# Transformer block with latent attention, a gated delta-rule branch and an MLP

A Trainium2 kernel in Tile, and a series of changes to it. Each change is traced through the code, then its result is given.

The kernel streams packed weight pieces through `raw`, `whi` and `wlo` buffers and multiplies them on the TensorE against activations held as a rounded high part and a remainder. Each `Group` accumulates into PSUM banks, mostly of `psA`, and is emptied by an `evac` function, while generators on four lanes (`L_MLA`, `L_CONV`, `L_SOLVE`, `L_TURN`) are woven between the matmuls to do norms, convolutions, attention and the triangular solve. Large tiles share the 23 slots of tag `b4`, smaller ones the 16 slots of tag `b2`, and side work uses the four `psB` banks. Tile orders every dependence, and `InOrder` and `tc.keep_in_program_order` also hold chosen instructions of one engine to the order of the code. Layout changes go through PE transposes or through a 32×32 DVE transpose and a round trip in DRAM.

## The inputs

The reference program's inputs, by name, type and shape:

~~~text
x: float32 [1, 256, 2048]
p: float32 [1, 1, 256, 256]
positions: int32 [1, 256]
mix_norm: float32 [1, 2048]
w_in: float32 [1, 2048, 10320]
conv_w: float32 [1, 4, 3072]
dt_bias: float32 [1, 8]
a_log: float32 [1, 8]
dn_out_norm: float32 [1, 128]
ckv_norm: float32 [1, 512]
w_kv_up: float32 [1, 512, 2048]
q_nope_norm: float32 [1, 128]
q_rope_norm: float32 [1, 64]
k_nope_norm: float32 [1, 128]
k_rope_norm: float32 [1, 64]
w_branch_a: float32 [1, 1024, 2048]
w_branch_b: float32 [1, 1024, 2048]
w_out: float32 [1, 2048, 2048]
mlp_norm: float32 [1, 2048]
w_mlp_up: float32 [1, 2048, 8192]
w_mlp_down: float32 [1, 8192, 2048]
ple_norm: float32 [1, 2048]
w_ple_gate: float32 [1, 2048, 2048]
w_ple: float32 [1, 256, 2048]
~~~

## The kernel

This version passes the check below. Parts that the changes do not touch are left out, as marked.

~~~python
from contextlib import ExitStack
import numpy as np
import concourse.bass as bass
import concourse.tile as tile
from concourse import mybir
from concourse._compat import with_exitstack
F32 = mybir.dt.float32
F32R = mybir.dt.float32r
I32 = mybir.dt.int32
AF = mybir.ActivationFunctionType
ALU = mybir.AluOpType
AX = mybir.AxisListType
PSUM = bass.MemoryType.PSUM
P = 128
T = 256
NT = 2
D = 2048
KD = D // P
EPS = 1e-6
HD = 128
NH = 8
ROPE = 64
QW = 192
SCALE = float(QW) ** -0.5
BIG = 1.0e30
C_K = 1024
C_V = 2048
C_Z = 3072
C_B = 4096
C_MQ = 4112
C_CKV = 5648
C_KR = 6160
C_GA = 6224
C_GB = 8272
BASE = 32
LEVELS = (32, 64)
STRIP = 8
NPIECE = 5
NSPIN = 10
SKEW = 64
PAD = 80
def _round12(v):
    m, e = np.frexp(v)
    return np.ldexp(np.round(m * 4096.0) / 4096.0, e)
# ... lines 45 to 48 left out
    def put(name, a):
        nonlocal n
        a = np.broadcast_to(np.asarray(a, np.float32), (P, a.shape[-1]))
        at[name] = (n, n + a.shape[-1])
        n += a.shape[-1]
        cols.append(a)
# ... lines 55 to 80 left out
CST, AT = _constants()
ROWS = (("mlp_norm", 16), ("ple_norm", 16), ("ckv_norm", 4),
        ("dn_out_norm", 1), ("q_nope_norm", 1), ("k_nope_norm", 1))
GCOL, NROWS = {}, 0
# ... lines 85 to 87 left out
P_CONV = NROWS
P_HW = P_CONV + 96
P_RG = P_HW + 16
P_POS = P_RG + 2 * ROPE
NPAR = P_POS + NT
XG = 2 * T
def _parameters(v):
    by_p = lambda a: np.ascontiguousarray(np.asarray(a, np.float32).reshape(-1, P).T)
    every = lambda a: np.broadcast_to(np.asarray(a, np.float32).reshape(1, -1), (P, a.size))
    cols = [by_p(v[name][0]) for name, _ in ROWS]
    cols.append(by_p(v["conv_w"][0]))
    cols += [every(v["a_log"][0]), every(v["dt_bias"][0]), every(v["q_rope_norm"][0]), every(v["k_rope_norm"][0])]
    pos = np.ascontiguousarray(np.asarray(v["positions"][0], np.int32).reshape(NT, P).T)
    cols.append(pos.view(np.float32))
    return np.ascontiguousarray(np.concatenate(cols, axis=1))
def _by_feature(a, nk):
    return np.ascontiguousarray(np.asarray(a, np.float32).T.reshape(nk, P, T).transpose(1, 0, 2))
def _packed_weights(steps, v):
    out = []
    for srcs, k in steps:
        out.append(np.concatenate([v[name][0][r0 + k * P : r0 + (k + 2) * P, c0 : c0 + n].reshape(2, P, n)
                                   for name, r0, c0, n in srcs], axis=2).transpose(1, 0, 2).reshape(-1))
    return np.ascontiguousarray(np.concatenate(out), np.float32)
class InOrder:
    def __init__(self, tc, engine):
        self.tc, self.engine, self.on = tc, engine, True
    def __getattr__(self, name):
        f = getattr(self.engine, name)
        def call(*args, **kwargs):
            i = f(*args, **kwargs)
            return self.tc.keep_in_program_order(i) if self.on else i
        return call
@with_exitstack
def hybrid_block(ctx: ExitStack, tc: tile.TileContext, a, dbg=None):
    nc = tc.nc
    dbg = dbg or {}
    act, dve, pe = InOrder(tc, nc.scalar), InOrder(tc, nc.vector), nc.tensor
    x, out = a["x"], a["out"]
    PLAN = a["plan"]
    cpool = ctx.enter_context(tc.tile_pool(name="cpool", bufs=1))
    wpool = ctx.enter_context(tc.tile_pool(name="wpool", bufs=1))
    lpool = ctx.enter_context(tc.tile_pool(name="lpool", bufs=1))
    tiny = ctx.enter_context(tc.tile_pool(name="tiny", bufs=2))
    dpool = ctx.enter_context(tc.tile_pool(name="dpool", bufs=2, space=bass.MemoryType.DRAM))
    psA = ctx.enter_context(tc.tile_pool(name="psA", bufs=4, space=PSUM))
    psB = ctx.enter_context(tc.tile_pool(name="psB", bufs=4, space=PSUM))
    RAW_BUFS, SPLIT_BUFS, AHEAD, BIG_BUFS, EARLY, CARRY, QUERIES = 5, 4, 3, 23, 8, 15, 15
    def big(name, dt=F32, shape=(P, 1024)):
        return lpool.tile(list(shape), dt, tag="b4", name=name, bufs=BIG_BUFS)
    def bank(name):
        return psB.tile([P, 512], F32, tag="ms", name=name)
    def acc(name):
        return psA.tile([P, 512], F32, tag="mm", name=name)
    def small(n, name, dt=F32):
        return tiny.tile([P, n], dt, tag=f"t{name}", name=name, bufs=1 if n == 64 else 2)
    def dump(name, ap):
        if name in dbg:
            nc.sync.dma_start(dbg[name], ap)
    def load_x(n, eng):
        t = big(f"x{n}", shape=(P, NT, 512))
        eng.dma_start(t, x[:, n * 512 : (n + 1) * 512].rearrange("(b p) d -> p b d", p=P))
        return t
    first_x = big("first_x", shape=(P, XG + KD))
    nc.scalar.dma_start(first_x, a["xT0"])
    x_pair = [first_x[:, :XG].rearrange("p (k t) -> p k t", k=2)] + [None] * 7
    x_quad = [None] * 4
    def load_xT(j):
        if x_quad[j // 2] is None:
            x_quad[j // 2] = big(f"xT{j // 2}", shape=(P, 4, T))
        x_pair[j] = x_quad[j // 2][:, 2 * (j % 2) : 2 * (j % 2) + 2, :]
        nc.sync.dma_start(x_pair[j], a["xT"][:, 2 * j : 2 * j + 2, :])
    cst = cpool.tile([P, CST.shape[1]], F32, name="cst")
    par = cpool.tile([P, NPAR], F32, name="par")
    warm = cpool.tile([P, 2], F32, name="warm")
    dve.memset(warm, 0.0)
    act.copy(warm[:, 0:1], warm[:, 1:2])
    spin = big("spin", shape=(P, 512))
    nc.gpsimd.memset(spin, 0.0)
    ones = cpool.tile([P, 2], F32, name="ones")
    nc.gpsimd.memset(ones, 1.0)
    idle = bank("idle")
    for _ in range(NSPIN):
        pe.matmul(idle, spin[:, :P].bitcast(F32R), spin.bitcast(F32R), start=True, stop=True)
    def C(name):
        lo, hi = AT[name]
        return cst[:, lo:hi]
# ... lines 174 to 178 left out
    def load_rest():
        tc.keep_in_program_order(nc.sync.dma_start(par, a["par"]))
        yield
        tc.keep_in_program_order(nc.sync.dma_start(cst, a["cst"]))
        yield
    def gain(name, k=0):
        if name == "mix_norm":
            return first_x[:, XG + k : XG + k + 1]
        c = GCOL[name] + k
        return par[:, c : c + 1]
    def rsqrt(src, n, mul, add, name, post=None, both=False):
        v = small(n, f"{name}v")
        dve.tensor_scalar(v, src, float(mul), float(add), ALU.mult, ALU.add)
# ... lines 192 to 207 left out
    def split(hi, lo, src):
        act.copy(hi, src)
        dve.tensor_tensor(lo, src, hi.bitcast(F32), ALU.subtract)
    class Acts:
        def __init__(self, name, nk, pool=None):
            self.name, self.pool = name, pool
            self.tiles = [None] * (nk // 2)
            self.ready = set()
        def alloc(self, n):
            t = (self.pool or big)(f"{self.name}{n}", F32R, (P, 2, 2, T))
            self.tiles[n] = t
            return t[:, :, 0, :], t[:, :, 1, :]
        def both(self, k):
            return self.tiles[k // 2][:, k % 2].rearrange("p a t -> p (a t)")
        def at(self, k, part, tb):
            return self.tiles[k // 2][:, k % 2, part, tb * P : (tb + 1) * P]
        def fill(self, k0, src, scales=None):
            yield
            for j in range(src.shape[2] // (2 * P)):
                hi, lo = self.alloc(k0 // 2 + j)
                tp = bank(f"tp_{self.name}{k0 + 2 * j}_")
                for k in range(2):
                    for tb in range(NT):
                        pe.transpose(
                            tp[:, k * T + tb * P : k * T + (tb + 1) * P],
                            src[:, tb, (2 * j + k) * P : (2 * j + k + 1) * P],
                            ident,
                        )
                tp = tp.rearrange("p (k t) -> p k t", k=2)
                if scales is None:
                    split(hi, lo, tp)
                else:
                    for k in range(2):
                        act.activation(hi[:, k, :], tp[:, k, :], AF.Copy, scale=scales[2 * j + k])
                    for k in range(2):
                        dve.scalar_tensor_tensor(lo[:, k, :], tp[:, k, :], scales[2 * j + k],
                                                 hi[:, k, :].bitcast(F32), ALU.mult, ALU.subtract)
                self.ready.update((k0 + 2 * j, k0 + 2 * j + 1))
                if j % 2 or 2 * j + 2 >= src.shape[2] // P:
                    yield
        def carry(self, k0):
            return Carry(self, k0)
    class Carry:
        def __init__(self, acts, k0):
            self.acts, self.k0, self.name = acts, k0, f"{acts.name}{k0}_"
            self.sq = big(f"sq_{self.name}", shape=(P, NT, 4, P))
            self.there = dpool.tile([NT, P, 4, P], F32, tag="there_sq", name=f"out_{self.name}")
        def turn(self, tb, src):
            tc.keep_in_program_order(
                nc.vector.transpose(self.sq[:, tb].rearrange("p j (k c) -> p k j c", k=4),
                                    src.rearrange("p (k j c) -> p k j c", k=4, j=4)))
            nc.gpsimd.dma_start(self.there[tb], self.sq[:, tb])
        def fetch(self, scales=None):
            land = big(f"land_{self.name}", shape=(P, 4 * NT, 4, 32))
            for j in range(4):
                nc.gpsimd.dma_start(land[32 * j : 32 * j + 32].rearrange("p q k c -> p q (k c)"),
                                    self.there[:, :, j, :].rearrange("b (i r) x -> r (b i) x", i=4))
            return self.landed(land, scales, clock[0] + CARRY)
        def landed(self, land, scales, due):
            acts, k0 = self.acts, self.k0
            while clock[0] < due:
                yield False
            for j in range(2):
                hi, lo = acts.alloc(k0 // 2 + j)
                act.on = dve.on = True
                for k in range(2):
                    v = land[:, :, 2 * j + k, :]
                    h = hi[:, k, :].rearrange("p (b c) -> p b c", c=32)
                    l = lo[:, k, :].rearrange("p (b c) -> p b c", c=32)
                    if scales is None:
                        split(h, l, v)
                    else:
                        s = scales[2 * j + k]
                        act.activation(h, v, AF.Copy, scale=s)
                        dve.scalar_tensor_tensor(l, v, s, h.bitcast(F32), ALU.mult, ALU.subtract)
                act.on = dve.on = False
                acts.ready.update((k0 + 2 * j, k0 + 2 * j + 1))
                yield
    bind = lambda f, *args: (lambda *more: f(*args, *more))
    class Lane:
        def __init__(self):
            self.work, self.last, self.gap = [], -9, 2
        def add(self, *gens):
            self.work.extend(gens)
        def step(self):
            while self.work:
                try:
                    return next(self.work[0]) is not False
                except StopIteration:
                    self.work.pop(0)
            return False
    lanes = [Lane() for _ in range(4)]
    L_MLA, L_CONV, L_SOLVE, L_TURN = lanes
    clock = [0, 0]
    def weave(force=False):
        clock[0] += 1
        for i in range(len(lanes)):
            n = (clock[1] + i) % len(lanes)
            if (force or clock[0] - lanes[n].last >= lanes[n].gap) and lanes[n].step():
                lanes[n].last = clock[0]
                clock[1] = n + 1
                return True
        return False
    def until(cond):
        stuck = 0
        while not cond():
            stuck = 0 if weave(True) else stuck + 1
            if stuck > 40:
                raise RuntimeError("side work cannot go on")
    class Group:
        room = None
        def __init__(self, acts, w, c0, n, nk, evac, before=None, w2=None, turned=None, r0=0):
            self.acts, self.n, self.nk, self.srcs = acts, n, nk, w2 or [(w, r0, c0, n)]
            self.evac, self.before, self.turned = evac, before, turned
            self.mate, self.mated, self.ps = None, False, None
        def pair(self, other, room=None):
            self.mate, other.mated, other.room = other, True, room
    def stream(groups):
# ... lines 326 to 338 left out
        def load(i):
            n = steps[i][0].n
            t = wpool.tile([P, 2, 512], F32, tag="raw", name=f"raw{i}", bufs=RAW_BUFS)
# ... lines 342 to 348 left out
        def cut(i):
            n = steps[i][0].n
            t = raws.pop(i)[:, :, :n]
            hi = wpool.tile([P, 2, 512], F32R, tag="whi", name=f"whi{i}", bufs=SPLIT_BUFS)
            room = wpool.tile([P, 1024 + 2 * SKEW], F32R, tag="wlo", name=f"wlo{i}", bufs=SPLIT_BUFS)
# ... lines 354 to 430 left out
    def squares(src, dst, name):
        junk = tiny.tile([P, 512], F32, tag="junk", name=f"junk_{name}", bufs=1)
        act.activation(junk, src, AF.Square, accum_out=dst)
    def total_rsqrt(ss, name):
        tot = small(NT, f"{name}t")
        dve.tensor_reduce(tot, ss, AX.X, ALU.add)
        return rsqrt(tot, NT, 1.0 / D, EPS, name)
    hT = Acts("hT", KD)
    rx = cpool.tile([P, NT], F32, name="rx")
    rxc = [rx[:, tb : tb + 1] for tb in range(NT)]
    done = set()
    def scaled(j, k):
        hi, lo = hT.alloc(j) if k == 0 else (hT.tiles[j][:, :, 0, :], hT.tiles[j][:, :, 1, :])
        act.activation(hi[:, k, :], x_pair[j][:, k, :], AF.Copy, scale=gain("mix_norm", 2 * j + k))
        dve.scalar_tensor_tensor(lo[:, k, :], x_pair[j][:, k, :], gain("mix_norm", 2 * j + k),
                                 hi[:, k, :].bitcast(F32), ALU.mult, ALU.subtract)
# ... lines 447 to 482 left out
    mpool = mix.enter_context(tc.tile_pool(name="mpool", bufs=1))
    def mid(name, dt=F32, shape=(P, 512), tag="b2", bufs=16):
        return mpool.tile(list(shape), dt, tag=tag, name=name, bufs=bufs)
    trig = cpool.tile([P, 2, NT, 32], F32, name="trig")
# ... lines 487 to 522 left out
    def rope(dst, src, tb, nh, name):
        cos = trig[:, 0, tb, :].unsqueeze(1).to_broadcast([P, nh, 32])
        sin = trig[:, 1, tb, :].unsqueeze(1).to_broadcast([P, nh, 32])
        x1, x2 = src[:, :, 0:32], src[:, :, 32:64]
        t1 = mid(f"rt1{name}", shape=(P, nh, 32), tag="ropet", bufs=4)
        t2 = mid(f"rt2{name}", shape=(P, nh, 32), tag="ropet", bufs=4)
        dve.tensor_tensor(t1, x1, cos, ALU.mult)
        dve.tensor_tensor(t2, x2, sin, ALU.mult)
        dve.tensor_tensor(dst[:, :, 0:32], t1, t2, ALU.subtract)
        t3 = mid(f"rt3{name}", shape=(P, nh, 32), tag="ropet", bufs=4)
        t4 = mid(f"rt4{name}", shape=(P, nh, 32), tag="ropet", bufs=4)
        dve.tensor_tensor(t3, x2, cos, ALU.mult)
        dve.tensor_tensor(t4, x1, sin, ALU.mult)
        dve.tensor_tensor(dst[:, :, 32:64], t3, t4, ALU.add)
    cT = Acts("cT", 4)
    krT = cpool.tile([P, T], F32, name="krT")
    nc.gpsimd.memset(krT[ROPE:, :], 0.0)
    ab = cpool.tile([P, NT, 16], F32, name="ab")
# ... lines 541 to 545 left out
        def work():
            ss = small(NT, "ckvs")
            for tb in range(NT):
                squares(t[:, tb, :], ss[:, tb : tb + 1], f"ckv{tb}")
            yield
            r = rsqrt(ss, NT, 1.0 / 512, EPS, "rckv")
            for tb in range(NT):
                dve.tensor_scalar(t[:, tb, :], t[:, tb, :], r[:, tb : tb + 1], None, ALU.mult)
            yield
            yield from cT.fill(0, t, [gain("ckv_norm", k) for k in range(4)])
# ... lines 556 to 561 left out
        def work():
            yield from rotary_tables()
            ss = small(NT, "krs")
            for tb in range(NT):
                squares_n(kr[:, tb, :], ss[:, tb : tb + 1], ROPE, f"kr{tb}")
            r = rsqrt(ss, NT, 1.0 / ROPE, EPS, "rkr")
            yield
            kd = mid("krd", shape=(P, NT, ROPE), tag="krd", bufs=1)
            for tb in range(NT):
                dve.scalar_tensor_tensor(kr[:, tb, :], kr[:, tb, :], r[:, tb : tb + 1],
                                               rg[:, 1, :], ALU.mult, ALU.mult)
                rope(kd[:, tb, :].unsqueeze(1), kr[:, tb, :].unsqueeze(1), tb, 1, f"k{tb}")
            yield
            yield
            tp = bank("tp_kr")
            for tb in range(NT):
                pe.transpose(tp[:ROPE, tb * P : (tb + 1) * P], kd[:, tb, :], ident)
            dve.tensor_copy(krT[:ROPE, :], tp[:ROPE, :T])
            mla["kr"] = True
            yield
# ... lines 582 to 584 left out
    def squares_n(src, dst, n, name):
        junk = tiny.tile([P, 512], F32, tag="junk", name=f"junk_{name}", bufs=1)
        act.activation(junk[:, :n], src, AF.Square, accum_out=dst)
    def queries(g, q, rot):
        sq = big(f"sq_q{g}", shape=(P, NT, 6, 64))
        there = dpool.tile([NT, P, 6, 64], F32, tag="there_q", name=f"out_q{g}")
        for tb in range(NT):
            for c0, nj, src in ((0, 4, q[:, tb, :, 0:HD]), (4, 2, rot[:, tb])):
                tc.keep_in_program_order(
                    nc.vector.transpose(sq[:, tb, c0 : c0 + nj].rearrange("p j (e c) -> p e j c", e=2),
                                        src.rearrange("p e (j c) -> p e j c", c=32)))
            nc.gpsimd.dma_start(there[tb], sq[:, tb])
        land, qr = mid(f"land_q{g}", shape=(P, 4 * NT, 2, 32)), mid(f"qrT{g}")
        nc.gpsimd.memset(qr[ROPE:, :], 0.0)
        for j in range(4):
            nc.gpsimd.dma_start(land[32 * j : 32 * j + 32].rearrange("p q e c -> p q (e c)"),
                                there[:, :, j, :].rearrange("b (i r) x -> r (b i) x", i=4))
        for j in range(2):
            for e in range(2):
                nc.gpsimd.dma_start(qr[32 * j : 32 * j + 32, e * T : (e + 1) * T].rearrange("p (q c) -> p q c", c=32),
                                    there[:, :, 4 + j, 32 * e : 32 * e + 32].rearrange("b (i r) c -> r (b i) c", i=4))
        L_TURN.add(queries_landed(g, land, qr, clock[0] + QUERIES))
        yield
    def queries_landed(g, land, qr, due):
        while clock[0] < due:
            yield False
        qn = mid(f"qnT{g}")
        for e in range(2):
            tc.keep_in_program_order(
                act.activation(qn[:, e * T : (e + 1) * T].rearrange("p (q c) -> p q c", c=32), land[:, :, e, :],
                               AF.Copy, scale=gain("q_nope_norm")))
        mla["qn"][g], mla["qr"][g] = qn, qr
        yield
    def evac_mq(g, ps):
        q = big(f"mq{g}", shape=(P, NT, 2, QW))
        for tb in range(NT):
            act.activation(q[:, tb].rearrange("p a b -> p (a b)"), ps[tb], AF.Copy, scale=rxc[tb])
        def work():
            ss = small(8, "mqs")
            for tb in range(NT):
                for e in range(2):
                    squares_n(q[:, tb, e, 0:HD], ss[:, 2 * tb + e : 2 * tb + e + 1], HD, f"qn{g}{tb}{e}")
                    squares_n(q[:, tb, e, HD:QW], ss[:, 4 + 2 * tb + e : 5 + 2 * tb + e], ROPE, f"qr{g}{tb}{e}")
                yield
            rn = rsqrt(ss[:, 0:4], 4, 1.0 / HD, EPS, "rqn")
            rr = rsqrt(ss[:, 4:8], 4, 1.0 / ROPE, EPS, "rqr")
            yield
            rot = mid(f"rot{g}", shape=(P, NT, 2, ROPE), tag="rot", bufs=2)
            for tb in range(NT):
                dve.tensor_tensor(q[:, tb, :, 0:HD], q[:, tb, :, 0:HD],
                                        rn[:, 2 * tb : 2 * tb + 2].unsqueeze(2).to_broadcast([P, 2, HD]), ALU.mult)
                dve.tensor_tensor(q[:, tb, :, HD:QW], q[:, tb, :, HD:QW],
                                        rr[:, 2 * tb : 2 * tb + 2].unsqueeze(2).to_broadcast([P, 2, ROPE]), ALU.mult)
                dve.tensor_tensor(q[:, tb, :, HD:QW], q[:, tb, :, HD:QW],
                                        rg[:, 0, :].unsqueeze(1).to_broadcast([P, 2, ROPE]), ALU.mult)
                rope(rot[:, tb], q[:, tb, :, HD:QW], tb, 2, f"q{g}{tb}")
                yield
            yield from queries(g, q, rot)
        L_MLA.add(work())
    obT = Acts("obT", 8)
    def evac_kv(g, ps):
        kn = mid(f"kn{g}", shape=(P, NT, 2, HD))
        v = mid(f"vb{g}", shape=(P, NT, 2, HD))
        mla["v"][g] = v
        ss = small(4, "kns")
        for tb in range(NT):
            pv = ps[tb].rearrange("p (h c d) -> p h c d", h=2, c=2)
            dve.tensor_copy(kn[:, tb], pv[:, :, 0, :])
            act.copy(v[:, tb], pv[:, :, 1, :])
        def work():
            for tb in range(NT):
                for e in range(2):
                    squares_n(kn[:, tb, e, :], ss[:, 2 * tb + e : 2 * tb + e + 1], HD, f"kn{g}{tb}{e}")
            r = rsqrt(ss, 4, 1.0 / HD, EPS, "rkn")
            yield
            dve.tensor_tensor(kn.rearrange("p a b c -> p (a b) c"), kn.rearrange("p a b c -> p (a b) c"),
                                    r.unsqueeze(2).to_broadcast([P, 4, HD]), ALU.mult)
            yield
            yield
            tn = bank(f"tp_kn{g}")
            for tb in range(NT):
                for e in range(2):
                    pe.transpose(tn[:, e * T + tb * P : e * T + (tb + 1) * P], kn[:, tb, e, :], ident)
            mla["kn"][g] = mid(f"knT{g}")
            act.activation(mla["kn"][g], tn, AF.Copy, scale=gain("k_nope_norm"))
            yield
            while not (mla["kr"] and mla["qn"][g] is not None):
                yield False
            yield from attention(g)
        L_MLA.add(work())
    def attention(g):
# ... lines 676 to 724 left out
    beta = cpool.tile([P, NT, NH], F32, name="beta")
    gate = cpool.tile([P, NT, NH], F32, name="gate")
    gmid_room = cpool.tile([P, 32], F32, name="gmid")
    nc.gpsimd.memset(gmid_room[:, NT * NH :], 0.0)
    gmid = gmid_room[:, : NT * NH].rearrange("p (b h) -> p b h", b=NT)
    gmid_there = dpool.tile([NT, NH, P], F32, tag="gmid", name="gmid_there", bufs=1)
    efrom = cpool.tile([P, NT, NH], F32, name="efrom")
    eto = cpool.tile([P, NT, NH], F32, name="eto")
    def gates():
# ... lines 734 to 755 left out
        dve.scalar_tensor_tensor(u, q, 2.0, u, ALU.mult, ALU.add)
        dve.scalar_tensor_tensor(gate, u, -1.0, ea.unsqueeze(1).to_broadcast([P, NT, NH]),
                                       ALU.mult, ALU.mult)
        yield
        yield
        yield
        yield
        ps = bank("gsum")[:, : 6 * NH].rearrange("p (m b h) -> p m b h", b=NT, m=3)
        for m, name in enumerate(("c_mid", "c_from", "c_to")):
            pe.matmul(ps[:, m].rearrange("p b h -> p (b h)"), C(name), gate.rearrange("p b h -> p (b h)"),
                      start=True, stop=True)
        dve.tensor_copy(gmid, ps[:, 0])
        turned = mid("gmidT", shape=(P, 32))
        dve.transpose(turned, gmid_room)
        for i in range(4):
            nc.gpsimd.dma_start(gmid_there.rearrange("b h p -> (b h) p")[:, 32 * i : 32 * i + 32],
                                turned[32 * i : 32 * i + NT * NH, :])
        act.activation(efrom, ps[:, 1], AF.Exp)
        act.activation(eto, ps[:, 2], AF.Exp)
        yield
    gdn = [dict() for _ in range(2)]
    def evac_conv(kind, half, ps):
        ev = big(f"ev{kind}{half}", shape=(P, NT, 512))
        for tb in range(NT):
            act.activation(ev[:, tb, :], ps[tb], AF.Copy, scale=rxc[tb])
        L_CONV.add(conv(kind, half, ev))
    def conv(kind, half, ev):
        yield
        acc = big(f"cv{kind}{half}", shape=(P, 4, T))
        for pair in range(2):
            tp = bank(f"tp_cv{kind}{half}{pair}").rearrange("p (h t) -> p h t", h=2)
            for e in range(2):
                for tb in range(NT):
                    h = 2 * pair + e
                    pe.transpose(tp[:, e, tb * P : (tb + 1) * P], ev[:, tb, h * P : (h + 1) * P], ident)
            for e in range(2):
                h = 2 * pair + e
                ct = "qkv".index(kind) * 8 + half * 4 + h
                w = lambda s: convw[:, (3 - s) * 24 + ct : (3 - s) * 24 + ct + 1]
                act.activation(acc[:, h, :], tp[:, e, :], AF.Copy, scale=w(0))
                for s in (1, 2, 3):
                    dve.scalar_tensor_tensor(acc[:, h, s:], tp[:, e, : T - s], w(s), acc[:, h, s:],
                                                   ALU.mult, ALU.add)
        yield
        y = acc
        act.activation(y.rearrange("p a b -> p (a b)"), acc.rearrange("p a b -> p (a b)"), AF.Silu)
        yield
        yield
        g = gdn[half]
        if kind in "qk":
            g[kind + "T"] = y
        if kind in "kv":
            tm = big(f"tm{kind}{half}", shape=(P, NT, 4, HD))
        ss = small(8, f"l2{kind}")
        for tb in range(NT):
            tp = bank(f"tp_tm{kind}{half}{tb}")
            for h in range(4):
                pe.transpose(tp[:, h * P : (h + 1) * P], y[:, h, tb * P : (tb + 1) * P], ident)
            if kind == "k":
                act.copy(tm[:, tb].rearrange("p a b -> p (a b)"), tp)
            if kind == "v":
                dve.tensor_tensor(tm[:, tb], v4(tp), per_head(g["norm"][:, tb]), ALU.mult)
            if kind in "qk":
                for h in range(4):
                    squares_n(tp[:, h * P : (h + 1) * P], ss[:, tb * 4 + h : tb * 4 + h + 1], HD, f"{kind}{half}{tb}{h}")
        yield
        if kind in "qk":
            flat = lambda t: t.rearrange("p a b -> p (a b)")
            if kind == "q":
                r = rsqrt(ss, 8, 1.0, EPS, "l2", post=HD**-0.5)
                rq = mid(f"rq{half}", shape=(P, NT, 4), tag="rq", bufs=2)
                dve.tensor_copy(flat(rq), r)
                g["rq"] = rq
            else:
                r, n2 = rsqrt(ss, 8, 1.0, EPS, "l2", both=True)
                kf = mid(f"kf{half}", shape=(P, 2, NT, 4), tag="kf", bufs=2)
                dve.tensor_tensor(flat(kf[:, 0]), r, n2, ALU.mult)
                dve.tensor_tensor(flat(kf[:, 1]), r, r, ALU.mult)
                dve.tensor_tensor(kf[:, 1], kf[:, 1], beta[:, :, half * 4 : half * 4 + 4], ALU.mult)
                g["norm"], g["by"] = kf[:, 0], kf[:, 1]
            yield
        if kind in "kv":
            g[kind] = tm
    def heads(ap, tb, half):
        return ap[:, tb, half * 4 : half * 4 + 4]
    def per_head(ap4):
        return ap4.unsqueeze(2).to_broadcast([P, 4, P])
    v4 = lambda t: t.rearrange("p (h d) -> p h d", h=4)
    def inverse(half):
        g = gdn[half]
        kT, qT = g["kT"], g["qT"]
        ats, dts = [], []
        for tb in range(NT):
            ts = slice(tb * P, (tb + 1) * P)
            dt = g["dt"][tb]
            for h in range(4):
                c = half * 4 + h
                hs = slice(h * P, (h + 1) * P)
                dve.scalar_tensor_tensor(dt[:, hs], dt[:, hs], gmid[:, tb, c : c + 1], C("cap"),
                                         ALU.subtract, ALU.min)
            act.activation(dt, dt, AF.Exp)
            dts.append(dt)
        yield
        for tb in range(NT):
            ts, dt = slice(tb * P, (tb + 1) * P), dts[tb]
            at, qk = mid(f"at{half}{tb}"), mid(f"qk{half}{tb}")
            for pair in range(2):
                ps = bank(f"kk{half}{tb}{pair}")
                for e in range(2):
                    h = 2 * pair + e
                    pe.matmul(ps[:, (2 * e) * P : (2 * e + 1) * P], kT[:, h, ts], kT[:, h, ts], start=True, stop=True)
                    pe.matmul(ps[:, (2 * e + 1) * P : (2 * e + 2) * P], kT[:, h, ts], qT[:, h, ts],
                              start=True, stop=True)
                for e in range(2):
                    h = 2 * pair + e
                    c = half * 4 + h
                    hs = slice(h * P, (h + 1) * P)
                    dve.scalar_tensor_tensor(at[:, hs], ps[:, (2 * e) * P : (2 * e + 1) * P],
                                             g["by"][:, tb, h : h + 1], dt[:, hs], ALU.mult, ALU.mult)
                    dve.tensor_tensor(qk[:, hs], ps[:, (2 * e + 1) * P : (2 * e + 2) * P], dt[:, hs], ALU.mult)
            g["qk", tb] = qk
            ats.append(at)
        yield
        def mask(name):
            return C(name).unsqueeze(1).to_broadcast([P, 4, P])
        def packed(name, tb, b):
            return mid(f"{name}{half}{tb}_{b}", shape=(P, 4, b), tag=name if name == "xx" else f"{name}{b}", bufs=2)
        nb, ns = P // BASE, BASE // STRIP
        nblk = NT * 4 * nb
        there = dpool.tile([NT, 4, nb, BASE, BASE], F32, tag="there", name=f"there{half}")
        back = dpool.tile([NT, 4, nb, BASE, BASE], F32, tag="back", name=f"back{half}")
        for tb in range(NT):
            for n in range(nb):
                ns_ = slice(n * BASE, (n + 1) * BASE)
                nc.gpsimd.dma_start(there[tb, :, n].rearrange("h j i -> j h i"), v4(ats[tb])[ns_, :, ns_])
        room = big(f"blk{half}", shape=(P, BASE * BASE))
        flip = big(f"flip{half}", shape=(P, BASE, BASE))
        work = big(f"strip{half}", shape=(P, 2, STRIP, BASE))
        sol, prod = work[:, 0], work[:, 1]
        for c in range(ns):
            nc.gpsimd.dma_start(room[c * nblk : (c + 1) * nblk], there.rearrange("b h n j i -> (b h n) (j i)"))
        unit = C("unit").rearrange("p (c j) -> p c j", j=BASE)
        act.copy(prod, unit)
        act.copy(sol[:, :, 0:1], unit[:, :, 0:1])
        for _ in range(7):
            yield
        tc.keep_in_program_order(
            act.activation(flip, room.rearrange("p (j i) -> p i j", i=BASE), AF.Copy, scale=-1.0))
        yield
        for i in range(1, BASE):
            dve.on = True
            dve.tensor_tensor(prod[:, :, :i], flip[:, i : i + 1, :i].to_broadcast([P, STRIP, i]), sol[:, :, :i], ALU.mult)
            dve.tensor_reduce(sol[:, :, i : i + 1].rearrange("p c o -> p (c o)"), prod[:, :, : i + 1], AX.X, ALU.add)
            dve.on = False
            if i % (3 if half else 2) == 0:
                yield
        turned = [mid(f"tr{half}{tb}", shape=(P, 4, BASE), tag="tr", bufs=2) for tb in range(NT)]
        for c in range(ns):
            nc.gpsimd.dma_start(
                back.rearrange("b h n c j -> (b h n) (c j)")[:, c * STRIP * BASE : (c + 1) * STRIP * BASE],
                sol[c * nblk : (c + 1) * nblk].rearrange("p c j -> p (c j)"))
        for tb in range(NT):
            nc.gpsimd.dma_start(turned[tb], back[tb].rearrange("h n c j -> (n c) h j"))
        inv_t, off, full, xx, cols = [None] * NT, [None] * NT, [None] * NT, [None] * NT, [None] * NT
        def masked(b):
            for tb in range(NT):
                off[tb] = mid(f"n{half}{tb}_{b}")
                dve.tensor_tensor(v4(off[tb]), v4(ats[tb]), mask(f"lv{b}"), ALU.mult)
# ... lines 924 to 926 left out
        for tb in range(NT):
            dve.on = True
            cols[tb] = packed("cols", tb, BASE)
            dve.transpose(cols[tb].rearrange("p h c -> p (h c)"), turned[tb].rearrange("p h c -> p (h c)"))
# ... lines 931 to 1036 left out
    def evac_z(half, ps):
        z = big(f"z{half}", shape=(P, NT, 512))
        for tb in range(NT):
            act.activation(z[:, tb, :], ps[tb], AF.Silu, scale=rxc[tb])
        L_SOLVE.add(gated(half, z))
# ... lines 1042 to 1059 left out
    yb, ga, yT = [None] * 4, [None] * 4, Acts("yT", KD)
    def evac_gate(store, name, n, ps):
        s = big(f"{name}{n}", shape=(P, NT, 512))
        for tb in range(NT):
            act.activation(s[:, tb, :], ps[tb], AF.Sigmoid, scale=rxc[tb])
        store[n] = s
    def evac_bb(n, ps):
        for tb in range(NT):
            dve.tensor_tensor(yb[n][:, tb, :], ps[tb], yb[n][:, tb, :], ALU.mult)
    def evac_ba(n, ps):
        way = yT.carry(4 * n)
        for tb in range(NT):
            dve.tensor_tensor(ga[n][:, tb, :], ps[tb], ga[n][:, tb, :], ALU.mult)
            dve.tensor_tensor(yb[n][:, tb, :], yb[n][:, tb, :], ga[n][:, tb, :], ALU.add)
            way.turn(tb, yb[n][:, tb, :])
        L_TURN.add(way.fetch())
    state = {}
    def enter_mlp():
        mix.close()
        state["pool"] = ctx.enter_context(tc.tile_pool(name="upool", bufs=1))
        gap = state["pool"].tile([P, PAD], F32, tag="gap", name="gap", bufs=1)
        nc.gpsimd.memset(gap[:, 0:1], 0.0)
    def apart(name, dt, shape):
        return state["pool"].tile(list(shape), dt, tag="n4", name=name, bufs=8)
    nT = Acts("nT", KD, apart)
    ss1 = cpool.tile([P, NT, 4], F32, name="ss1")
    r1sq = cpool.tile([P, NT], F32, name="r1sq")
    xs = [None] * 4
    def reload_x():
        enter_mlp()
        for n in range(4):
            xs[n] = load_x(n, nc.sync)
    def residual(n, ps, acts, ss, name, norm, scale=None):
        way = acts and acts.carry(4 * n)
        for tb in range(NT):
# ... lines 1095 to 1104 left out
    def evac_wo(n, ps):
        residual(n, ps, nT, ss1, "n", "mlp_norm")
        if n == 3:
            r1 = total_rsqrt(ss1, "r1")
            dve.tensor_tensor(r1sq, r1, r1, ALU.mult)
    w_in, wa, wb, wo, wkv = "w_in", "w_branch_a", "w_branch_b", "w_out", "w_kv_up"
    def decays(half):
        gdn[half]["dt"] = [mid(f"dt{half}{tb}") for tb in range(NT)]
        for tb in range(NT):
            row = gmid_there[tb, half * 4 : half * 4 + 4].rearrange("h p -> (h p)")
            nc.gpsimd.dma_start(gdn[half]["dt"][tb], row.unsqueeze(0).to_broadcast([P, 512]))
    def solve(half):
        while mla["ob"] < 3:
            yield False
        if half == 0:
            decays(0)
        while mla["ob"] < 4 or not all(c in gdn[half] for c in ("qT", "kT", "k", "v", "rq")):
            yield False
        yield from inverse(half)
        if half == 0:
            decays(1)
        yield from recur(half)
    def evac_v(half, ps):
        evac_conv("v", half, ps)
        L_SOLVE.add(solve(half))
    groups = [
        Group(hT, w_in, C_B, 464, KD, evac_first, w2=[(w_in, 0, C_B, 400), (w_in, 0, C_KR, 64)]),
        Group(hT, w_in, C_CKV, 512, KD, evac_ckv),
    ]
    for g in range(4):
        if g:
            groups.append(Group(hT, w_in, C_MQ + 384 * g, 384, KD, bind(evac_mq, g)))
        if g > 1:
            groups.append(Group(cT, wkv, 512 * (g - 2), 512, 4, bind(evac_kv, g - 2)))
    for g in (2, 3):
        groups.append(Group(cT, wkv, 512 * g, 512, 4, bind(evac_kv, g)))
    def conv_group(kind, half):
        evac = bind(evac_v, half) if kind == "v" else bind(evac_conv, kind, half)
        return Group(hT, w_in, {"q": 0, "k": C_K, "v": C_V}[kind] + 512 * half, 512, KD, evac)
    def branch(n):
        return [
            Group(hT, w_in, C_GB + 512 * n, 512, KD, bind(evac_gate, yb, "gb", n)),
            Group(obT, wb, 512 * n, 512, 8, bind(evac_bb, n)),
        ]
    groups += [conv_group(kind, 0) for kind in "kqv"]
    groups += branch(0)
    groups += [conv_group(kind, 1) for kind in "kqv"]
    for n in (1, 2, 3):
        groups += branch(n)
    for half in range(2):
        groups.append(Group(hT, w_in, C_Z + 512 * half, 512, KD, bind(evac_z, half)))
    for n in range(4):
        groups.append(Group(hT, w_in, C_GA + 512 * n, 512, KD, bind(evac_gate, ga, "ga", n)))
    for n in range(4):
        groups.append(Group(oaT, wa, 512 * n, 512, 8, bind(evac_ba, n)))
    for n in range(4):
        groups.append(Group(yT, wo, 512 * n, 512, KD, bind(evac_wo, n), before=reload_x if n == 0 else None))
    groups[-4].pair(groups[-3], bank)
    wu, wd, wg, wp = "w_mlp_up", "w_mlp_down", "w_ple_gate", "w_ple"
    uT = [Acts(f"uT{c}", KD) for c in range(4)]
    def piece(name):
        return state["pool"].tile([P, T], F32, tag="u1", name=name, bufs=6)
    def evac_up(c, n, ps):
# ... lines 1168 to 1176 left out
        uT[c].ready.update(range(4 * n, 4 * n + 4))
    gT = Acts("gT", KD)
    ss2 = cpool.tile([P, NT, 4], F32, name="ss2")
    r2 = cpool.tile([P, NT], F32, name="r2")
    r2c = [r2[:, tb : tb + 1] for tb in range(NT)]
    def evac_down(c, n, ps):
        if c < 3:
            residual(n, ps, None, None, "", None, r1sq)
            return
        residual(n, ps, gT, ss2, "g", "ple_norm", r1sq)
        if n == 3:
            dve.tensor_copy(r2, total_rsqrt(ss2, "r2"))
    pT = Acts("pT", 2)
    pw = [None] * 4
    def load_p():
        t = big("pt", shape=(P, 2, T))
        nc.sync.dma_start(t, a["pT"])
        yield
        yield
        split(*pT.alloc(0), t)
        pT.ready.update((0, 1))
        yield
    def evac_pw(n, ps):
        t = big(f"pw{n}", shape=(P, NT, 512))
        for tb in range(NT):
            act.copy(t[:, tb, :], ps[tb])
        pw[n] = t
    def evac_ple(n, c0, width, ps, blocks=range(NT)):
        s = big(f"sg{n}_{c0}", shape=(P, NT, 512))[:, :, :width]
        cs = slice(c0, c0 + width)
        for tb in blocks:
            act.activation(s[:, tb, :], ps[tb], AF.Sigmoid, scale=r2c[tb])
            dve.tensor_tensor(s[:, tb, :], s[:, tb, :], pw[n][:, tb, cs], ALU.mult)
            dve.tensor_tensor(s[:, tb, :], s[:, tb, :], xs[n][:, tb, cs], ALU.add)
            eng = nc.scalar if tb == 0 else nc.sync
            eng.dma_start(out[tb * P : (tb + 1) * P, n * 512 + c0 : n * 512 + c0 + width], s[:, tb, :])
    def up(c):
        for n in range(4):
            groups.append(Group(nT, wu, c * 2048 + n * 512, 512, KD, bind(evac_up, c, n),
                                turned=(acc, bank)[n % 2]))
    def down(c):
        for n in range(4):
            before = (lambda: L_MLA.add(load_p())) if c == 3 and n == 0 else None
            groups.append(Group(uT[c], wd, 512 * n, 512, KD, bind(evac_down, c, n), before=before, r0=c * 2048))
# ... lines 1221 to 1236 left out
def kernel(**inputs):
# ... lines 1238 to 1254 left out
    for name, m in arrays.items():
        aps[name] = nc.dram_tensor(f"in_{name}", m.shape, F32, kind="ExternalInput").ap()
    aps["weights"] = nc.dram_tensor("in_weights", (nw,), F32, kind="ExternalInput").ap()
    aps["out"] = nc.dram_tensor("out", (T, D), F32, kind="ExternalOutput").ap()
# ... lines 1259 to 1265 left out
~~~

## The check

Each version is built for the chip and then run in the instruction-level simulator with its race detector on. The run must end, and the outputs must be finite and agree with the reference within bounds. A version can fail by a data race (a PSUM bank conflict among them), a semaphore race, a deadlock, NaN or inf, wrong values, a read of memory that it has not written, or a refusal by the build. The simulator fills memory that was never written with NaN and refuses most reads of bytes that still belong to an earlier tile. Tile gives a tile its slot at its first write; tiles of one tag take their slots in the order in which the code first writes them, while other ready work may be reordered; a deadlock over slots is found when the kernel is built.

## Change 1, to the kernel above

~~~diff
--- before.py
+++ after.py
@@ -131,7 +131,7 @@
     dpool = ctx.enter_context(tc.tile_pool(name="dpool", bufs=2, space=bass.MemoryType.DRAM))
     psA = ctx.enter_context(tc.tile_pool(name="psA", bufs=4, space=PSUM))
     psB = ctx.enter_context(tc.tile_pool(name="psB", bufs=4, space=PSUM))
-    RAW_BUFS, SPLIT_BUFS, AHEAD, BIG_BUFS, EARLY, CARRY, QUERIES = 5, 4, 3, 23, 8, 15, 15
+    RAW_BUFS, SPLIT_BUFS, AHEAD, BIG_BUFS, EARLY, CARRY, QUERIES = 5, 4, 3, 21, 8, 15, 15
     def big(name, dt=F32, shape=(P, 1024)):
         return lpool.tile(list(shape), dt, tag="b4", name=name, bufs=BIG_BUFS)
     def bank(name):
@@ -248,8 +248,8 @@
         def carry(self, k0):
             return Carry(self, k0)
     class Carry:
-        def __init__(self, acts, k0):
-            self.acts, self.k0, self.name = acts, k0, f"{acts.name}{k0}_"
+        def __init__(self, acts, k0, name=None):
+            self.acts, self.k0, self.name = acts, k0, name or f"{acts.name}{k0}_"
             self.sq = big(f"sq_{self.name}", shape=(P, NT, 4, P))
             self.there = dpool.tile([NT, P, 4, P], F32, tag="there_sq", name=f"out_{self.name}")
         def turn(self, tb, src):
@@ -257,12 +257,14 @@
                 nc.vector.transpose(self.sq[:, tb].rearrange("p j (k c) -> p k j c", k=4),
                                     src.rearrange("p (k j c) -> p k j c", k=4, j=4)))
             nc.gpsimd.dma_start(self.there[tb], self.sq[:, tb])
-        def fetch(self, scales=None):
+        def moved(self):
             land = big(f"land_{self.name}", shape=(P, 4 * NT, 4, 32))
             for j in range(4):
                 nc.gpsimd.dma_start(land[32 * j : 32 * j + 32].rearrange("p q k c -> p q (k c)"),
                                     self.there[:, :, j, :].rearrange("b (i r) x -> r (b i) x", i=4))
-            return self.landed(land, scales, clock[0] + CARRY)
+            return land
+        def fetch(self, scales=None):
+            return self.landed(self.moved(), scales, clock[0] + CARRY)
         def landed(self, land, scales, due):
             acts, k0 = self.acts, self.k0
             while clock[0] < due:
@@ -778,27 +780,32 @@
         ev = big(f"ev{kind}{half}", shape=(P, NT, 512))
         for tb in range(NT):
             act.activation(ev[:, tb, :], ps[tb], AF.Copy, scale=rxc[tb])
-        L_CONV.add(conv(kind, half, ev))
-    def conv(kind, half, ev):
-        yield
-        acc = big(f"cv{kind}{half}", shape=(P, 4, T))
-        for pair in range(2):
-            tp = bank(f"tp_cv{kind}{half}{pair}").rearrange("p (h t) -> p h t", h=2)
-            for e in range(2):
-                for tb in range(NT):
-                    h = 2 * pair + e
-                    pe.transpose(tp[:, e, tb * P : (tb + 1) * P], ev[:, tb, h * P : (h + 1) * P], ident)
-            for e in range(2):
-                h = 2 * pair + e
-                ct = "qkv".index(kind) * 8 + half * 4 + h
-                w = lambda s: convw[:, (3 - s) * 24 + ct : (3 - s) * 24 + ct + 1]
-                act.activation(acc[:, h, :], tp[:, e, :], AF.Copy, scale=w(0))
-                for s in (1, 2, 3):
-                    dve.scalar_tensor_tensor(acc[:, h, s:], tp[:, e, : T - s], w(s), acc[:, h, s:],
-                                                   ALU.mult, ALU.add)
-        yield
-        y = acc
-        act.activation(y.rearrange("p a b -> p (a b)"), acc.rearrange("p a b -> p (a b)"), AF.Silu)
+        L_TURN.add(send(kind, half, ev))
+    def send(kind, half, ev):
+        yield
+        way = Carry(None, 0, f"cv{kind}{half}")
+        for tb in range(NT):
+            way.turn(tb, ev[:, tb, :])
+        L_CONV.add(conv(kind, half, way.moved(), clock[0] + CARRY))
+        yield
+    def conv(kind, half, land, due):
+        while clock[0] < due:
+            yield False
+        acc = mpool.tile([P, 4, T + 4], F32, tag="acc", name=f"cv{kind}{half}", bufs=2)
+        nc.gpsimd.memset(acc[:, :, T:], 0.0)
+        chunks = lambda t: t.rearrange("p (q c) -> p q c", c=32)
+        for h in range(4):
+            ct = "qkv".index(kind) * 8 + half * 4 + h
+            w = lambda s: convw[:, (3 - s) * 24 + ct : (3 - s) * 24 + ct + 1]
+            act.on = dve.on = True
+            act.activation(chunks(acc[:, h, 0:T]), land[:, :, h, :], AF.Copy, scale=w(0))
+            for s in (1, 2, 3):
+                out = chunks(acc[:, h, s : s + T])
+                dve.scalar_tensor_tensor(out, land[:, :, h, :], w(s), out, ALU.mult, ALU.add)
+            act.on = dve.on = False
+            yield
+        y = land.rearrange("p q k c -> p (q k c)").rearrange("p (a t) -> p a t", a=4)
+        act.activation(y, acc[:, :, 0:T], AF.Silu)
         yield
         yield
         g = gdn[half]
@@ -1148,8 +1155,11 @@
         ]
     groups += [conv_group(kind, 0) for kind in "kqv"]
     groups += branch(0)
-    groups += [conv_group(kind, 1) for kind in "kqv"]
-    for n in (1, 2, 3):
+    groups.append(conv_group("k", 1))
+    groups.append(conv_group("q", 1))
+    groups += branch(1)
+    groups.append(conv_group("v", 1))
+    for n in (2, 3):
         groups += branch(n)
     for half in range(2):
         groups.append(Group(hT, w_in, C_Z + 512 * half, 512, KD, bind(evac_z, half)))
~~~

The conv path's PE transposes of `ev` are replaced by a `Carry` round trip through DRAM, with a new two-deep `acc` tag in `mpool`, `BIG_BUFS` lowered to 21, and half 1's v group placed after `branch(1)`. Two things are to be checked: whether 21 `b4` slots serve every `big` tile without a circular wait, and whether `mpool` with both `acc` buffers fits in SBUF.

When q1's `send` runs, `b4` holds eight `hT` tiles, read until the `C_GA` groups, and four `obT` tiles, read until `branch(3)`. It also holds `gb0`, kept for `evac_ba`; `land_cvk0`, `land_cvq0`, `tmk0`, `tmv0`, kept for `recur(0)`; `land_cvk1`, kept for half 1; and `evq1`. `flip0` and `strip0` are live because `inverse(0)` spreads its 31 rows over 15 yields. That is 8 + 4 + 1 + 4 + 1 + 1 + 2 = 21, every slot.

`sq_cvq1` is the next tile. Its `nc.vector.transpose` is kept in program order, and so are the rows, traced under `dve.on = True`. Rows traced later stand behind it, so `flip0` and `strip0` stay and `recur(0)` frees nothing. `evq1` is freed only after the two transposes into `sq_cvq1`. `gb1` comes later in the tag, so groups gb1 and wb1 keep all four `psA` banks, and the groups that would end `hT` and `obT` never run. The circle is closed.

At the second place, `acc` takes 2 × 4160 = 8320 bytes against 8192 given back, and adds no edge to it.

Verdict: it deadlocks.

Result: the version deadlocked.

~~~text
DeadlockException: Deadlock detected!
Tile sq_cvq1_3449 (needed by I-3451, InstStreamTranspose from kernel.py::257) is waiting for a slot of tag 'b4' of pool 'lpool' (bufs=21); all of that tag's slots are held by evq1_3416, flip0_3159, gb0_2738, hT0_140, hT1_149, hT2_158, hT3_188, hT4_212, hT5_235, hT6_258, hT7_281, land_cvk0_1984, land_cvk1_3268, land_cvq0_2387, obT0_1839, obT1_2397, obT2_2782, obT3_2993, strip0_3160, tmk0_2468, tmv0_3030.
Tile ps112_0_3811 (needed by I-3813, InstMatmult from kernel.py::413) is waiting for a slot of tag 'mm' of pool 'psA' (bufs=4); all of that tag's slots are held by ps100_0_3431, ps100_1_3432, ps108_0_3691, ps108_1_3692.
[cut]
~~~

## Change 2, to the kernel above

This one passes the check and is taken as given; a later change starts from it.

~~~diff
--- before.py
+++ after.py
@@ -1147,9 +1147,8 @@
             Group(obT, wb, 512 * n, 512, 8, bind(evac_bb, n)),
         ]
     groups += [conv_group(kind, 0) for kind in "kqv"]
-    groups += branch(0)
     groups += [conv_group(kind, 1) for kind in "kqv"]
-    for n in (1, 2, 3):
+    for n in (0, 1, 2, 3):
         groups += branch(n)
     for half in range(2):
         groups.append(Group(hT, w_in, C_Z + 512 * half, 512, KD, bind(evac_z, half)))
~~~

## Change 3, on top of change 2

~~~diff
--- before.py
+++ after.py
@@ -639,7 +639,17 @@
                                         rg[:, 0, :].unsqueeze(1).to_broadcast([P, 2, ROPE]), ALU.mult)
                 rope(rot[:, tb], q[:, tb, :, HD:QW], tb, 2, f"q{g}{tb}")
                 yield
-            yield from queries(g, q, rot)
+            tn, tr = bank(f"tp_qn{g}"), bank(f"tp_qr{g}")
+            for tb in range(NT):
+                for e in range(2):
+                    pe.transpose(tn[:, e * T + tb * P : e * T + (tb + 1) * P], q[:, tb, e, 0:HD], ident)
+                    pe.transpose(tr[:ROPE, e * T + tb * P : e * T + (tb + 1) * P], rot[:, tb, e, :], ident)
+            mla["qn"][g] = mid(f"qnT{g}")
+            act.activation(mla["qn"][g], tn, AF.Copy, scale=gain("q_nope_norm"))
+            mla["qr"][g] = mid(f"qrT{g}")
+            nc.gpsimd.memset(mla["qr"][g][ROPE:, :], 0.0)
+            dve.tensor_copy(mla["qr"][g][:ROPE, :], tr[:ROPE, :])
+            yield
         L_MLA.add(work())
     obT = Acts("obT", 8)
     def evac_kv(g, ps):
@@ -1138,18 +1148,13 @@
             groups.append(Group(cT, wkv, 512 * (g - 2), 512, 4, bind(evac_kv, g - 2)))
     for g in (2, 3):
         groups.append(Group(cT, wkv, 512 * g, 512, 4, bind(evac_kv, g)))
-    def conv_group(kind, half):
-        evac = bind(evac_v, half) if kind == "v" else bind(evac_conv, kind, half)
-        return Group(hT, w_in, {"q": 0, "k": C_K, "v": C_V}[kind] + 512 * half, 512, KD, evac)
-    def branch(n):
-        return [
-            Group(hT, w_in, C_GB + 512 * n, 512, KD, bind(evac_gate, yb, "gb", n)),
-            Group(obT, wb, 512 * n, 512, 8, bind(evac_bb, n)),
-        ]
-    groups += [conv_group(kind, 0) for kind in "kqv"]
-    groups += [conv_group(kind, 1) for kind in "kqv"]
-    for n in (0, 1, 2, 3):
-        groups += branch(n)
+    for half in range(2):
+        groups.append(Group(hT, w_in, C_K + 512 * half, 512, KD, bind(evac_conv, "k", half)))
+        groups.append(Group(hT, w_in, 512 * half, 512, KD, bind(evac_conv, "q", half)))
+        groups.append(Group(hT, w_in, C_V + 512 * half, 512, KD, bind(evac_v, half)))
+    for n in range(4):
+        groups.append(Group(hT, w_in, C_GB + 512 * n, 512, KD, bind(evac_gate, yb, "gb", n)))
+        groups.append(Group(obT, wb, 512 * n, 512, 8, bind(evac_bb, n)))
     for half in range(2):
         groups.append(Group(hT, w_in, C_Z + 512 * half, 512, KD, bind(evac_z, half)))
     for n in range(4):
~~~

The call to `queries` in `evac_mq` is replaced by PE transposes into banks `tn` and `tr`, copied to `qnT` and `qrT`, and the group list is written out without its helpers. Two things are to be checked: whether the four `psB` banks and the `b2` slots are always freed without a circular wait, and whether `qnT` and `qrT` hold the layout `attention` reads, fully written.

`tn` and `tr` take two of the four `psB` banks. Their eight transposes need only `q`, `rot` and `ident`; one `act.activation` empties `tn` and one `dve.tensor_copy` empties `tr`. In `b2` each g writes `qnT` and `qrT`. `L_MLA` runs its generators first in, first out, so the query work of g = 0, 1, 2 precedes the kv work of g = 0, while that of g = 3 follows `attention(0)`. Six query tiles, four `kn`, four `vb` and one `knT` make 15 of 16, and `kn0` leaves after its transposes.

Column `e * T + tb * P + t` receives token t of block tb and head e, with the feature on the partition, where `gain("q_nope_norm")` is a per-partition scale. Four 128-column transposes fill all 512 columns of each bank. `tr` is written and read only in rows below `ROPE`; the memset fills the other 64 rows of `qrT`. Both `mla` entries are set before the next yield, so a generator that finds `mla["qn"][g]` also finds `mla["qr"][g]`. The group list keeps its order and columns.

Verdict: it passes the check.

Result: the version passed the check.

## Change 4, on top of change 3

~~~diff
--- before.py
+++ after.py
@@ -639,17 +639,7 @@
                                         rg[:, 0, :].unsqueeze(1).to_broadcast([P, 2, ROPE]), ALU.mult)
                 rope(rot[:, tb], q[:, tb, :, HD:QW], tb, 2, f"q{g}{tb}")
                 yield
-            tn, tr = bank(f"tp_qn{g}"), bank(f"tp_qr{g}")
-            for tb in range(NT):
-                for e in range(2):
-                    pe.transpose(tn[:, e * T + tb * P : e * T + (tb + 1) * P], q[:, tb, e, 0:HD], ident)
-                    pe.transpose(tr[:ROPE, e * T + tb * P : e * T + (tb + 1) * P], rot[:, tb, e, :], ident)
-            mla["qn"][g] = mid(f"qnT{g}")
-            act.activation(mla["qn"][g], tn, AF.Copy, scale=gain("q_nope_norm"))
-            mla["qr"][g] = mid(f"qrT{g}")
-            nc.gpsimd.memset(mla["qr"][g][ROPE:, :], 0.0)
-            dve.tensor_copy(mla["qr"][g][:ROPE, :], tr[:ROPE, :])
-            yield
+            yield from queries(g, q, rot)
         L_MLA.add(work())
     obT = Acts("obT", 8)
     def evac_kv(g, ps):
@@ -857,11 +847,15 @@
         ats, dts = [], []
         for tb in range(NT):
             ts = slice(tb * P, (tb + 1) * P)
-            dt = g["dt"][tb]
+            ps = bank(f"gr{half}{tb}")
+            for h in range(4):
+                c = half * 4 + h
+                pe.transpose(ps[:, h * P : (h + 1) * P], gmid[:, tb, c : c + 1].to_broadcast([P, P]), ident)
+            dt = mid(f"dt{half}{tb}")
             for h in range(4):
                 c = half * 4 + h
                 hs = slice(h * P, (h + 1) * P)
-                dve.scalar_tensor_tensor(dt[:, hs], dt[:, hs], gmid[:, tb, c : c + 1], C("cap"),
+                dve.scalar_tensor_tensor(dt[:, hs], ps[:, hs], gmid[:, tb, c : c + 1], C("cap"),
                                          ALU.subtract, ALU.min)
             act.activation(dt, dt, AF.Exp)
             dts.append(dt)
~~~

`evac_mq` calls `queries` again, and `inverse` builds its rows by PE transposes of broadcast `gmid` columns into a bank and a new `dt` tile, while `decays` is still called. Two things are to be checked: whether the `b2` slots serve the `dt` tiles of both `decays` and `inverse` without a circular wait, and whether each transposed bank holds the rows formerly loaded from `gmid_there`.

`decays` takes two `b2` tiles per half; each is written by one DMA and now read by no instruction, so that DMA is its last access and frees the slot. `inverse` writes its own two `dt` tiles. With two `at` and two `qk` tiles that is six of 16, and the last readers of `dt` are the `at` and `qk` lines of the same call. `decays(1)` is traced after `inverse(0)`. In `queries`, `land_q` leaves after the two activations in `queries_landed`. The release of `land_q` needs `qnT`, and that of the `dt` tiles of `inverse` needs `at` and `qk`, all asked for later; the first is as in change 2, which passes the check, and the second fits within these six of 16.

The transposed operand has `gmid[j, tb, c]` on partition j in all 128 columns, so every row of the result holds `gmid[j, tb, c]` at column j. `gmid_there[tb, c, j]` carried that same value to column `h * P + j` of every partition. Four transposes fill 4 × 128 = 512 columns, the whole bank, before the four `dve.scalar_tensor_tensor` read it. Only `ps` is in PSUM; `gmid` and `C("cap")` are in SBUF, within the one PSUM tensor input that the Trainium skill's PSUM page allows a VectorE instruction. `dt` is written in full before `AF.Exp`.

Verdict: it passes the check.

Result: the version passed the check.
